# A change to a kernel

A Trainium2 kernel in Tile. Each change is traced through the code before it is run; then its result is given, and at the end why.

## The inputs

From the reference program:

~~~python
D_MODEL = 1024
BATCH = 1
SEQ = 512
DEPTH = 1
MEM_LEN = 256
RET_HEADS = 4
RET_HEAD_DIM = 128
RET_WIDTH = RET_HEADS * RET_HEAD_DIM
DIFF_HEADS = 4
DIFF_HALF_DIM = 64
DIFF_V_DIM = 2 * DIFF_HALF_DIM
DIFF_WIDTH = DIFF_HEADS * DIFF_V_DIM
MIX_WIDTH = RET_WIDTH + DIFF_WIDTH
IN_COLS = 4 * RET_WIDTH + 3 * DIFF_WIDTH
MEM_HEADS = 4
MEM_HEAD_DIM = D_MODEL // MEM_HEADS
D_FF = 2816
CHUNK = 128
Q_BLOCK = 128
EPS = 1e-6
NEG_BIG = -1e30
NEG_INF = -1e30
BIG = 1e30
NSA_HEADS = 16
NSA_GROUPS = 4
NSA_HPG = NSA_HEADS // NSA_GROUPS
NSA_DH = 64
NSA_SCALE = NSA_DH ** -0.5
CMP_BLOCK = 32
CMP_STRIDE = 16
CMP_HIDDEN = 128
SEL_BLOCK = 64
SEL_TOPK = 16
N_LOCAL_FORCED = 2
WINDOW = 512
SEL_QBLOCK = 32
WIN_QBLOCK = 128
ML_HEADS = 4
ML_DH = 128
ML_CHUNK = 64
CONV_WIDTH = 4
MEM_DH = 128
MEM_SCALE = MEM_DH ** -0.5
D_FF_2 = -(-8 * D_MODEL // (3 * 256)) * 256
N_BRANCH = 3
NSA_Q = NSA_HEADS * NSA_DH
NSA_KV = NSA_GROUPS * NSA_DH
ML_W = ML_HEADS * ML_DH
def setup_inputs(seed=0):
    out = dict(first_inputs(seed))
    for name, value in second_inputs(seed + 1).items():
        if name != "x":
            out[name + "_2"] = value
    return out
def setup_inputs(seed=0):
    import zlib
    import numpy as np
    out = dict(_drawn_inputs(seed))
    spreads = {}
    factors = {'norm_ffn1': 3.304,
     'ret_norm': 5.545,
     'diff_q_norm': 4.184,
     'diff_k_norm': 4.155,
     'diff_norm': 3.497,
     'norm_mem_q': 8.0,
     'norm_mem_kv': 8.0,
     'mem_q_norm': 8.0,
     'mem_k_norm': 8.0,
     'norm_ffn2': 6.054,
     'cmp_pe_k_2': 64.0,
     'ml_conv_b_2': 28.545,
     'g_mem_2': 5.377,
     'cmp_w1_k_2': 5.018,
     'cmp_w2_k_2': 5.064,
     'cmp_pe_v_2': 8.0,
     'ml_head_g_2': 8.0}
    for name, (base, spread) in spreads.items():
        noise = np.random.default_rng([zlib.crc32(name.encode()), seed]).standard_normal(out[name].shape)
        drawn = base * np.exp(spread * noise) if base else spread * noise
        out[name] = __import__('jax').numpy.asarray(drawn.astype(out[name].dtype))
    for name, factor in factors.items():
        out[name] = (out[name] * factor).astype(out[name].dtype)
    return out
~~~

## The kernel

This version passes the check below. Parts that the changes do not touch are left out, as marked.

~~~python
import math
from contextlib import ExitStack
import concourse.bass as bass
import concourse.tile as tile
from concourse import mybir
from concourse._compat import with_exitstack
F32 = mybir.dt.float32
F32R = mybir.dt.float32r
BF16 = mybir.dt.bfloat16
AF = mybir.ActivationFunctionType
ALU = mybir.AluOpType
AX = mybir.AxisListType
P = 128
S = 512
NT = S // P
D = 1024
KD = D // P
FF = 2816
NF = FF // P
EPS = 1e-6
GAINS = ["norm_ffn1", "norm_mix", "norm_mem_q", "norm_mem_kv", "norm_ffn2", "norm_out",
         "g_pre_mix_2", "g_mem_2", "g_post_mix_2", "g_pre_ffn_2", "g_post_ffn_2"]
# ... lines 23 to 26 left out
class Ctx:
    def __init__(self, ctx, tc, aps):
        self.tc = tc
        self.nc = tc.nc
        self.a = aps
# ... lines 32 to 39 stand in the diff
        self.hv = None
        self.qv = None
    def nm(self, s):
        self.n += 1
        return f"{s}_{self.n}"
    def q(self, shape, dt=F32):
        return self.qp.tile(shape, dt, tag="q", name=self.nm("q"))
    def b(self, shape=(P, 512), dt=F32):
        return self.bp.tile(list(shape), dt, tag="b", name=self.nm("b"))
    def half(self, dt=F32):
        if self.hv is None or self.hv[1] != dt:
            self.hv = (self.q([P, 2, 512], dt), dt)
            return self.hv[0][:, 0, :]
        t = self.hv[0][:, 1, :]
        self.hv = None
        return t
# ... lines 56 to 69 left out
    def ps(self, shape=(P, 512)):
        return self.psp.tile(list(shape), F32, tag="ps", name=self.nm("ps"))
    def copy_hi(self, out, in_, gain=None):
        if gain is None:
            return self.nc.scalar.copy(out, in_)
        return self.nc.scalar.mul(out, in_, gain)
    def lo(self, out, in_, hi, gain=None):
        if gain is None:
            return self.nc.vector.tensor_sub(out, in_, hi.bitcast(F32))
        return self.nc.vector.scalar_tensor_tensor(out, in_, gain, hi.bitcast(F32), op0=ALU.mult, op1=ALU.subtract)
    def split(self, hi, lo, in_, gain=None, pin=False):
        a = self.copy_hi(hi, in_, gain)
        b = self.lo(lo, in_, hi, gain)
# ... lines 83 to 98 stand in the diff
        self.order = []
        self.raw = {}
        self.hl = {}
# ... lines 102 to 110 stand in the diff
            n = 1
            for v in src.shape[1:]:
                n *= v
# ... lines 114 to 126 stand in the diff
                h = k.q([P, n], F32R)
                l = k.q([P, n], F32R)
                k.split(h, l, t)
                self.hl[self.ns] = (h, l)
            else:
                self.hl[self.ns] = (t, None)
# ... lines 133 to 138 stand in the diff
        for n in range(2):
# ... lines 140 to 146 stand in the diff
                k.nc.sync.dma_start(x[d], xT[d])
            for n in range(2):
                k.nc.sync.dma_start(raw[n][:, c], self.order[n][1][:, c])
            if d == 0:
                k.nc.sync.dma_start(gains, k.a["gains"])
            else:
                k.nc.sync.dma_start(x[d], xT[d])
            k.nc.sync.dma_start(x[d + 1], xT[d + 1])
# ... lines 155 to 162 stand in the diff
        self.n += 1
        return r
class Norm:
    def __init__(self, k, cols=S, scale=None):
        self.k, self.cols, self.scale = k, cols, scale
        self.acc = k.b([P, cols])
        self.first = True
    def add_fast(self, x):
        k = self.k
        t = self.acc if self.first else k.b([P, self.cols])
        k.nc.scalar.activation(t, x, AF.Square)
        if not self.first:
            k.nc.vector.tensor_add(self.acc, self.acc, t)
        self.first = False
    def add(self, x, gain=None):
        k = self.k
        t = self.acc if self.first else k.b([P, self.cols])
        if gain is None:
            k.nc.gpsimd.tensor_tensor(t, x, x, op=ALU.mult)
        else:
            k.nc.scalar.activation(t, x, AF.Square, scale=gain)
        if not self.first:
            k.nc.gpsimd.tensor_tensor(self.acc, self.acc, t, op=ALU.add)
        self.first = False
    def sums(self):
        k = self.k
        nt = self.cols // P
        p = k.ps([P, nt])
        for t in range(nt):
            k.mm(p[:, t : t + 1], self.acc[:, t * P : (t + 1) * P], k.ones[:, 0:1], True, True)
        return p
    def finish(self, out_t=None, out_b=None):
        k = self.k
        nt = self.cols // P
        p = self.sums()
        v = k.small([P, nt], "nv")
        k.nc.vector.tensor_scalar(v, p, 1.0 / D, EPS, op0=ALU.mult, op1=ALU.add)
        r = k.small([P, nt], "nr") if out_t is None else out_t
        k.rsqrt(r, v)
        return lambda: k.bcast(r, nt, out_b)
# ... lines 203 to 205 left out
def _bcast(k, r, nt, out=None):
    dg = k.b([P, nt, P])
    for t in range(nt):
        k.nc.vector.tensor_scalar(dg[:, t, :], k.ident, r[:, t : t + 1], None, op0=ALU.mult)
    p = k.ps([P, nt * P])
    for t in range(nt):
        k.mm(p[:, t * P : (t + 1) * P], k.ones, dg[:, t, :], True, True)
    o = k.b([P, nt * P]) if out is None else out
    k.nc.scalar.copy(o, p)
    return o
Ctx.rsqrt = _rsqrt
Ctx.bcast = _bcast
# ... lines 218 to 268 stand in the diff
                w = k.W.next((key, d, f // 8))
            c = f % 8
            k.mm3(p, w[0][:, c * P : (c + 1) * P], w[1][:, c * P : (c + 1) * P],
                  g[f][:, 0, :], g[f][:, 1, :], f == 0, f == NF - 1)
        yield d, p
def next_x(k, x, xs, d, gain, norm, pin=False):
    t = k.q([P, 2, S], F32R)
# ... lines 276 to 281 stand in the diff
        debt += c * rate
        while debt > 0 and fill is not None:
            f = next(fill, None)
            if f is None:
                fill = None
# ... lines 287 to 292 stand in the diff
        nonlocal first
        if first is not None:
            r = first()
            first = r if callable(r) else None
    def flush():
        while pend:
            pend.pop(0)()
    for si, (kind, key, take) in enumerate(specs):
        if kind == "T":
            w = k.W.next(key)
            n = xs[0].shape[-1]
            p = k.ps([P, n])
            for kk in range(KD):
                k.mm3(p, w[0][:, kk * P : (kk + 1) * P], w[1][:, kk * P : (kk + 1) * P],
                      xs[kk][:, 0, :], xs[kk][:, 1, :], kk == 0, kk == KD - 1)
                if si == 1 and kk in (1, 4):
# ... lines 309 to 313 left out
        else:
            n = xs[0].shape[-1] // P
            ps = [k.ps() for _ in range(n)]
            for s in range(4):
                w = k.W.next(key + (s,))
                for j in range(2):
                    kk = 2 * s + j
# ... lines 321 to 344 left out
class Mixer:
    def __init__(self, k):
        self.k = k
    def order(self, W, a):
# ... lines 349 to 372 left out
    def head_specs(self, rt):
# ... lines 374 to 376 left out
        def norm(lst):
            def take(p, t):
                z = k.b()
                nc.scalar.mul(z, p, rt[:, t : t + 1])
                sq = k.b()
                head_norm(k, z, z, 64, 8, sq)
                lst.append(z)
            return take
        def vals(lst):
            def take(p, t):
                if t % 2 == 0:
                    lst.append(k.q([P, 2, 512]))
                nc.scalar.mul(lst[-1][:, t % 2, :], p, rt[:, t : t + 1])
            return take
        return norm(self.qz), norm(self.kz), vals(self.v), vals(self.rv)
    def q_stack(self):
        k, nc = self.k, self.k.nc
        self.Q = []
        for h in range(4):
# ... lines 396 to 399 left out
            g0, g1 = self.qg[0:64], self.qg[64:128]
# ... lines 401 to 423 left out
    def attention(self, cat):
# ... lines 425 to 487 left out
        steps = [(h, i) for h in range(4) for i in range(NT)]
# ... lines 489 to 511 left out
    def ret_specs(self, rb):
        k, nc = self.k, self.k.nc
        self.rq, self.rk, self.rg = [], [], []
        def tr(lst):
            def take(p):
                t = k.half()
                nc.vector.tensor_mul(t, p, rb)
                lst.append(t)
            return take
        def gate(p):
# ... lines 522 to 588 left out
class Memory:
    M = 256
    def __init__(self, k, src, gain):
        nc = k.nc
        self.k = k
        self.xs, self.norm = [], None
        self.rt = None
        norm = Norm(k, self.M)
        for d in range(0, KD, 2):
            raw = k.b([P, 2, self.M])
# ... lines 599 to 604 left out
        self.norm = norm
    def finish(self, tag):
        k = self.k
        self.rt = k.const([P, 2], "rt_" + tag)
        self.rb = k.b([P, self.M])
        return self.norm.finish(self.rt, self.rb)
class MemAttn:
    def __init__(self, k):
        self.k = k
        self.kz = [[], []]
        self.K, self.V = [], {}
# ... lines 616 to 624 left out
    def kv(self, mem):
        k, nc = self.k, self.k.nc
        def keys(c):
            def take(p, t):
                z = k.b()
                nc.scalar.mul(z, p, mem.rt[:, t : t + 1])
                sq = k.b()
                head_norm(k, z, z, 256, 2, sq)
                self.kz[c].append(z)
            return take
        def vals(c):
            def take(p, t):
                v = k.q([P, 2, 512], F32R)
                k.split(v[:, 0, :], v[:, 1, :], p, mem.rt[:, t : t + 1])
                self.V[t, c] = v
# ... lines 640 to 661 left out
    def queries(self, c, rt):
        k, nc = self.k, self.k.nc
        self.qz = getattr(self, "qz", {})
        def take(p, t):
            z = k.half()
            nc.scalar.mul(z, p, rt[:, t : t + 1])
            sq = k.b()
            head_norm(k, z, z, 256, 2, sq)
            self.qz[c, t] = z
# ... lines 671 to 784 left out
class Mlstm:
    def __init__(self, k, rt, rb):
        self.k, self.rt, self.rb = k, rt, rb
        self.q, self.kk, self.v, self.o = [], [], [], []
        self.hg = k.const([P, 4], "hg")
        k.nc.vector.tensor_scalar(self.hg, k.vec["head_g"], 0.5, None, op0=ALU.mult)
    def conv(self, lst, base):
        k, nc = self.k, self.k.nc
        W = k.vec["conv_w"].rearrange("p (c j) -> p c j", j=4)
        def take(p):
            c = base + len(lst)
            z = k.b()
            nc.vector.tensor_mul(z, p, self.rb)
            y = k.half()
            nc.scalar.activation(y, z, AF.Identity, bias=k.vec["conv_b"][:, c : c + 1], scale=W[:, c, 3:4])
            for j in range(3):
                n = 3 - j
                nc.vector.scalar_tensor_tensor(y[:, n:], z[:, : S - n], W[:, c, j : j + 1], y[:, n:], op0=ALU.mult, op1=ALU.add)
            nc.scalar.activation(z, y, AF.Tanh, scale=0.5)
            nc.vector.scalar_tensor_tensor(y, z, 1.0, y, op0=ALU.add, op1=ALU.mult)
            lst.append(y)
# ... lines 806 to 817 left out
    def gates(self, p):
# ... lines 819 to 828 left out
        G = k.q([P, 2, S])
# ... lines 830 to 875 left out
    def core(self, y):
# ... lines 877 to 883 left out
        def A(h):
# ... lines 885 to 890 left out
            for j in range(NT):
                d = k.half()
                for i in range(j, NT):
                    src = dg[:, j, :] if i == j else pe[:, i * P : (i + 1) * P]
# ... lines 895 to 948 left out
def merge(k, b, xs, ys, rb, yd, prev):
# ... lines 950 to 955 left out
    for d in range(KD):
        w = k.W.next(("gm", b, d))
        p = k.ps()
        for kk in range(KD):
# ... lines 960 to 965 left out
        def gate(p=p, t=t):
# ... lines 967 to 971 left out
        for kk in range(n):
# ... lines 973 to 986 left out
def merge_last(k, ys, gd, prev, cat):
# ... lines 988 to 996 left out
    ps = {}
    def product(d, ks):
        if d not in ps:
            ps[d] = k.ps(), k.W.next(("proj", 0, d))
        p, w = ps[d]
        for kk in ks:
            k.mm3(p, w[0][:, kk * P : (kk + 1) * P], w[1][:, kk * P : (kk + 1) * P],
                  ys[kk][:, 0, :], ys[kk][:, 1, :], kk == 0, kk == n - 1)
# ... lines 1005 to 1020 left out
class Nsa:
# ... lines 1022 to 1028 left out
    def __init__(self, k, rt, rb):
        self.k, self.rt, self.rb = k, rt, rb
        self.V = [None] * NT
        self.Kg, self.Qg = {}, {}
        self.cz = {}
        self.at = (0, 0)
        self.done = 0
# ... lines 1036 to 1038 left out
    def take_v(self, p, t):
        k = self.k
        v = k.q([P, 2, 4, 2, 64], F32R)
        src = p.rearrange("p (b g d) -> p b g d", b=2, g=4)
# ... lines 1043 to 1046 left out
    def take_c(self, which, c):
        def take(p):
            k, nc = self.k, self.k.nc
            if c == 0:
                self.cz[which] = k.q([P, 4, 256])
            z = self.cz[which]
            for j in range(2):
                r = slice(64 * j, 64 * j + 64)
                for par in range(2):
                    nc.vector.tensor_mul(z[64 * par : 64 * par + 64, 2 * c + j, :], p[r, par::2], self.rb[r, par::2])
        return take
    def compress(self):
        k, nc = self.k, self.k.nc
        w1, acc = {}, {}
        for which in "kv":
# ... lines 1062 to 1064 left out
        for which in "kv":
            acc[which] = k.b([P, P])
            self.pe_sum(nc.gpsimd if which == "k" else nc.vector, which, w1[which], acc[which])
        for which in "kv":
# ... lines 1069 to 1074 left out
            pb = k.ps([P, 2])
# ... lines 1076 to 1105 left out
    def second(self, which, hid):
# ... lines 1107 to 1123 left out
    def take_k(self, g):
        def take(p):
            k, nc = self.k, self.k.nc
            z = k.b()
            nc.vector.tensor_mul(z, p, self.rb)
            kh = k.q([P, NT, 2, P], F32R)
            kl = k.q([P, NT, 2, P], F32R)
            for b in range(2):
                r, o = slice(64 * b, 64 * b + 64), slice(64 - 64 * b, 128 - 64 * b)
                v = z[r].rearrange("p (j t) -> p j t", j=NT)
                k.split(kh[r, :, b, :], kl[r, :, b, :], v)
                nc.gpsimd.tensor_copy(kh[o, :, b, :], kh[r, :, b, :].bitcast(F32))
                nc.gpsimd.tensor_copy(kl[o, :, b, :], kl[r, :, b, :].bitcast(F32))
            self.Kg[g] = (kh, kl)
        return take
    def take_q(self, g, c):
        def take(p):
# ... lines 1141 to 1203 left out
        self.gate = gq.rearrange("p t (h c) -> p t h c", c=3)
# ... lines 1205 to 1208 left out
    def attention(self, yd):
# ... lines 1210 to 1219 left out
        gate = self.gate
# ... lines 1221 to 1262 left out
        def out(g, i, o):
            t = k.b()
            nc.scalar.copy(t[0:64], o[64:128])
            y = ydst[g]
            ov = o[0:64].rearrange("p (c h t) -> p c h t", c=2, h=2)
            tv = t[0:64].rearrange("p (c h t) -> p c h t", c=2, h=2)
            for h in range(2):
                nc.vector.tensor_add(y[64 * h : 64 * h + 64, :, i * P : (i + 1) * P], ov[:, :, h, :], tv[:, :, h, :])
        steps = [(g, i) for g in range(4) for i in range(NT)]
        prs, outs = {}, {}
        queue = []
        def pv(n, j, b, t):
            g, i = steps[n]
            first = n not in outs
# ... lines 1277 to 1291 left out
        for n in range(len(steps) + 1):
# ... lines 1293 to 1300 left out
            if n > 0:
                g1, i1 = steps[n - 1]
# ... lines 1303 to 1338 left out
def out_proj(k, key, cat, kord):
    for d0 in range(0, KD, 2):
        ps = [k.ps(), k.ps()]
        ws = [k.W.next((key, d0)), k.W.next((key, d0 + 1))]
        n = len(kord)
        cuts = [(kord[:-1], (0, 1)), (kord[-1:], (0, 1))] if d0 == 0 else [(kord, (0,)), (kord, (1,))]
        for ks, ds in cuts:
            for d in ds:
                for kk in ks:
                    w = ws[d]
                    k.mm3(ps[d], w[0][:, kk * P : (kk + 1) * P], w[1][:, kk * P : (kk + 1) * P],
                          cat[kk][:, 0, :], cat[kk][:, 1, :], kk == kord[0], kk == kord[-1])
                if kord[-1] in ks and d0 > 0:
# ... lines 1352 to 1356 left out
def tile_block(ctx: ExitStack, tc: tile.TileContext, aps, out):
    nc = tc.nc
    k = Ctx(ctx, tc, aps)
    W = k.W = Stream(k)
    dr = ctx.enter_context(tc.tile_pool(name="dr", bufs=1, space=bass.MemoryType.DRAM))
    k.ones = k.const([P, P], "ones")
    nc.vector.memset(k.ones, 1.0)
# ... lines 1364 to 1375 stand in the diff
            if c is None:
                break
            ns -= c
    ffn_order(0, "ffn1_w1", "ffn1_w3", "ffn1_w2")
    Mixer(k).order(W, aps)
    MemAttn(k).order_kv(W, aps)
    for d in range(KD):
        W.add(("w_out", d), aps["w_out"][d])
    MemAttn(k).order_q(W, aps)
    for n in range(4):
        W.add(("k2", n), aps["w_k2"][n])
    for s in range(4):
        W.add(("v2", 0, s), aps["w_v2"][0][:, s * 1024 : (s + 1) * 1024])
    for d in range(KD):
        W.add(("mo", d), aps["mem_w_o"][d])
    ffn_order(1, "ffn2_w1", "ffn2_w3", "ffn2_w2")
    second_order(W, aps)
    gains = k.const([P, len(GAINS), KD], "gains")
    G = {n: gains[:, i, :] for i, n in enumerate(GAINS)}
    x = [k.half() for d in range(KD)]
    first = W.start(x, aps["xT"], gains)
    k.ident = k.const([P, P], "ident")
    nc.sync.dma_start(k.ident, aps["ident"])
    vecs = k.const([P, sum(w for _, w in VECS)], "vecs")
    nc.sync.dma_start(vecs, aps["vecs"])
    k.vec, o = {}, 0
# ... lines 1402 to 1414 stand in the diff
        next_x(k, x, xs, d, G["norm_mix"][:, d : d + 1], norm)
    M = Mixer(k)
    M.consts()
    rt = k.rt = k.const([P, NT], "rt")
    rb = k.rb = k.const([P, S], "rb")
    tq, tk, tv, trv = M.head_specs(rt)
    u = units(k, [("R", (n, 0), t) for n, t in (("dq", tq), ("dk", tk), ("dv", tv), ("rv", trv))], xs,
              lambda: norm.finish(rt, rb))
# ... lines 1423 to 1428 left out
    tq, tk, tg = M.ret_specs(rb)
# ... lines 1430 to 1439 left out
    xs, norm = [], Norm(k)
# ... lines 1441 to 1451 left out
    def take_k2(p):
        t = k.b([P, 256])
        nc.vector.tensor_mul(t, p, mem2.rb)
        nc.sync.dma_start(k2d[n2[0]], t)
        n2[0] += 1
    def take_v2(p, t):
        o = k.b()
        nc.scalar.mul(o, p, mem2.rt[:, t : t + 1])
        nc.sync.dma_start(v2d[t], o)
    fill = units(k, [("T", ("k2", n), take_k2) for n in range(4)] + [("R", ("v2", 0), take_v2)], mem2.xs,
                 lambda: mem2.finish("m2"))
    cat = [None] * KD
    def attn():
        yield from MA.attention([0, 1], cat)
        yield from MA.q_stack(1)
# ... lines 1467 to 1478 stand in the diff
    for d, p in ffn_down(k, "ffn2_w2", g):
        nc.vector.scalar_tensor_tensor(x[d], p, 0.5, x[d], op0=ALU.mult, op1=ALU.add)
        next_x(k, x, xs, d, gc[:, d : d + 1], norm)
        norm5.add(x[d], G["norm_out"][:, d : d + 1])
    run_all(second_mix(k, G, x, xs, norm, norm5, k2d, v2d, dr, out))
def second_order(W, a):
# ... lines 1485 to 1510 left out
            W.add(("nq", 2 * g + c), a["w_nq"][2 * g + c])
    for n in range(*Nsa.GATES[3:]):
        W.add(("gm0", n), a["w_gm"][n])
    for d in range(KD):
# ... lines 1515 to 1523 stand in the diff
    nc, W = k.nc, k.W
    rt, rb = k.rt, k.rb
    x5d = dr.tile([KD, P, S], F32, name="x5d")
    def first():
        pa, pb = norm.sums(), norm5.sums()
        v = k.small([P, NT], "nv")
        r4 = k.small([P, NT], "r4")
        nc.vector.tensor_scalar(v, pa, 1.0 / D, EPS, op0=ALU.mult, op1=ALU.add)
        k.rsqrt(r4, v)
        v5 = k.small([P, NT], "v5")
        nc.vector.tensor_mul(v5, pb, r4)
        nc.vector.tensor_mul(v5, v5, r4)
        nc.vector.tensor_scalar(v5, v5, 1.0 / D, EPS, op0=ALU.mult, op1=ALU.add)
        k.rsqrt(rt, v5)
        nc.vector.tensor_mul(rt, rt, r4)
        def second():
            k.bcast(rt, NT, rb)
            r4b = k.bcast(r4, NT)
            for d in range(KD):
                nc.vector.scalar_tensor_tensor(x[d], x[d], G["norm_out"][:, d : d + 1], r4b, op0=ALU.mult, op1=ALU.mult)
                nc.sync.dma_start(x5d[d], x[d])
# ... lines 1545 to 1553 left out
    ns = Nsa(k, rt, rb)
    yield from units(k, [("T", ("q2", h), take_q2) for h in range(4)] + [("R", ("mlv", 0), ml.take_v)], xs, first)
    x.clear()
    for h in range(0, 4, 2):
        t2 = k.q([P, 2, 2, 256], F32R)
        for j in range(2):
            raw = k.b([P, 256])
# ... lines 1561 to 1563 left out
    for t in range(2):
        raw = k.b()
# ... lines 1566 to 1588 left out
    def take_gate(d):
        def take(p):
            t = k.b()
            nc.vector.tensor_mul(t, p, rb)
            nc.scalar.activation(t, t, AF.Tanh, scale=0.5)
            nc.sync.dma_start(gd[d], t)
# ... lines 1595 to 1606 left out
    def fill2():
        for g in range(4):
            u = units(k, [("T", ("gm0", n), take_gate(n)) for n in range(*ns.GATES[g : g + 2])], xs)
            yield from part(u, ns.TP * 650)
            yield from ns.compressed_t(g)
            yield from u
            if g < 3:
                yield lambda: ns.at >= (g, ns.FROM)
                yield from ns.group(g + 1, xs)
        xs.clear()
        for c in range(3):
            yield lambda: ns.done > c
            load_y(c)
            yield 2000
    yield from weave2(ns.attention(ynd), fill2(), ns.rate)
    load_y(3)
    cat = []
    yield from merge_last(k, ys, gd, Yd[1], cat)
    del ys
    for d in range(KD):
# ... lines 1627 to 1633 stand in the diff
    halves = (slice(0, 256), slice(256, 512))
    yw = [[], []]
    pns = [Norm(k, 256), Norm(k, 256)]
    def product(h, d):
        p = k.ps([P, 256])
        w, c = ws[d], halves[h]
        for kk in range(KD):
            k.mm3(p, w[0][:, kk * P : (kk + 1) * P], w[1][:, kk * P : (kk + 1) * P],
                  cat[kk][:, 0, c], cat[kk][:, 1, c], kk == 0, kk == KD - 1)
        t = k.quarter()
        yw[h].append(t)
        nc.scalar.copy(t, p)
        pns[h].add_fast(t)
    def resid(h):
        last = pns[h].finish()
        return lambda: resid2(h, last())
    def resid2(h, pb):
        c = halves[h]
        norm = Norm(k, 256)
        for d in range(KD):
# ... lines 1654 to 1660 stand in the diff
        product(0, d)
    product(1, 0)
    last = resid(0)
    product(1, 1)
    last()
    for d in range(2, KD):
        product(1, d)
    del ws
    cat.clear()
    def finish():
        last = [n.finish(None, rbf[:, c]) for n, c in norms]
        def second():
            for f in last:
# ... lines 1674 to 1681 stand in the diff
    for t in range(NT):
        o = k.q([P, 2, S])
        for c in range(2):
            p = k.ps()
            for d in range(4):
                k.tr(p[:, d * P : (d + 1) * P], x[4 * c + d][:, t * P : (t + 1) * P])
            nc.scalar.copy(o[:, c, :], p)
        xt.append(o)
    x.clear()
    ffn_out(k, "down", g, xt, gb, out)
def ffn_out(k, key, g, xt, gb, out):
    nc = k.nc
    last = 6
    ps = [[k.ps(), k.ps()] for t in range(NT)]
    def chunk(t, f, w, cs=(0, 1)):
# ... lines 1697 to 1706 stand in the diff
            for j, w in enumerate(ws):
                chunk(t, NF - last + j, w, cs)
        ss = k.small([P, 2], "os")
        ys = []
        for c in range(2):
# ... lines 1712 to 1714 left out
            ys.append(y)
# ... lines 1716 to 1719 left out
        for c, y in enumerate(ys):
            nc.vector.scalar_tensor_tensor(y, y, r, xt[t][:, c, :], op0=ALU.mult, op1=ALU.add)
            (nc.sync, nc.scalar)[c].dma_start(out[t][:, c * 512 : (c + 1) * 512], y)
def weave2(main, fill, rate):
    debt, gate = 0.0, None
    def step():
# ... lines 1726 to 1728 left out
        gate = None
# ... lines 1730 to 1732 left out
        elif callable(f):
            gate = f
# ... lines 1735 to 1751 left out
    while True:
        f = step()
        if f is None:
            break
        yield f
    assert fill is None
def _stat(w):
    import numpy as np
    K, N = w.shape
    return np.ascontiguousarray(w.reshape(K // P, P, N // P, P).transpose(2, 1, 0, 3)).reshape(N // P, P, K)
def _mov(w):
    import numpy as np
    K, N = w.shape
    return np.ascontiguousarray(w.reshape(K // P, P, N // 512, 512).transpose(2, 1, 0, 3)).reshape(N // 512, P, K * 4)
def _host(inputs):
    import numpy as np
    i = {n: np.asarray(v) for n, v in inputs.items()}
    o = {}
# ... lines 1770 to 1777 stand in the diff
    o["w_out"] = _stat(i["w_out"][0])
    o["w_mk"], o["w_mv"] = _mov(i["mem_w_kv"][0][:, :D]), _mov(i["mem_w_kv"][0][:, D:])
    o["w_mq"], o["mem_w_o"] = _mov(i["mem_w_q"][0]), _stat(i["mem_w_o"][0])
# ... lines 1781 to 1787 stand in the diff
    c = lambda j, a, b: w[:, off[j] + a : off[j] + b]
    o["w_q2"] = _stat(c(6, 0, 512))
    o["w_mlv"] = _mov(c(3, 1024, 1536))
    o["w_nv"] = _mov(np.concatenate([c(1, 768, 1024), c(1, 1280, 1536)], axis=1))
    o["w_mlqk"] = _stat(c(3, 0, 1024))
    z = lambda n: np.zeros((D, n), np.float32)
    o["w_gt"] = _stat(np.concatenate([c(4, 0, 4), z(28), c(4, 4, 8), z(28), c(2, 0, 48), z(16)], axis=1))
    o["w_mlo"] = _stat(c(5, 0, 512))
    o["w_nck"], o["w_ncv"] = _stat(c(1, 0, 256)), _stat(c(1, 256, 512))
    o["w_nk"] = _stat(np.concatenate([c(1, b + 64 * g, b + 64 * g + 64) for g in range(4) for b in (512, 1024)], axis=1))
    o["w_nq"] = _stat(c(0, 0, 1024))
    o["w_gm"] = _stat(c(7, 0, 3072))
    for n in ("w_proj_nsa", "w_proj_ml", "w_proj_mem", "w_out", "w_ffn_in"):
        o[n if n != "w_out" else "w_out_2"] = _stat(i[n + "_2"][0])
    o["w_ffn_down"] = i["w_ffn_down_2"][0].reshape(NF, P, D)
# ... lines 1803 to 1830 left out
def kernel(**inputs):
# ... lines 1832 to 1836 left out
    arrays, aps = {}, {}
    for name, a in host.items():
        arrays[f"in_{name}_dram"] = a
        aps[name] = nc.dram_tensor(f"in_{name}_dram", a.shape, mybir.dt.from_np(a.dtype), kind="ExternalInput").ap()
# ... lines 1841 to 1846 left out
~~~

## The check

Each version is built for the chip and then run in the instruction-level simulator with its race detector on. The run must end, and the outputs must be finite and agree with the reference within bounds. A version can fail by a data race, a semaphore race, a deadlock, NaN or inf, wrong values, a read of memory that it has not written, or a refusal by the build. The simulator fills memory that was never written with NaN and refuses most reads of bytes that still belong to an earlier tile. Tile gives a tile its slot at its first write; tiles of one tag take their slots in the order in which the code first writes them, while other ready work may be reordered; a deadlock over slots is found when the kernel is built. The race detector takes semaphore waits and drains, with what follows from them, as order. Queue order serves between TensorE's matmuls and transposes, except in the row-tile case below; on another engine it does not order a compute instruction's write after an earlier compute instruction's read, whatever the distance. It also counts as data races, when nothing orders them, two engines on one PSUM bank and 32-partition quadrant, reads included; two matmuls from different row tiles of one tiling mode into one bank and quadrant; and two Pool instructions in which different Q7 cores both read or both write the same 16 partitions, the cores being counted from each operand's start partition. A wait on an engine's compute instruction covers its earlier compute instructions. Most reads of SBUF or PSUM bytes last written under another tensor's name are refused, padding included.

## Change 1, to the kernel above

~~~diff
--- before.py
+++ after.py
@@ -32,8 +32,8 @@
         pool = lambda name, bufs, **kw: ctx.enter_context(tc.tile_pool(name=name, bufs=bufs, **kw))
         self.cp = pool("cp", 1)
         self.rawp = pool("raw", Stream.RAW)
-        self.qp = pool("q", 41)
-        self.bp = pool("b", 8)
+        self.qp = pool("q", 38)
+        self.bp = pool("b", 10)
         self.sp = pool("sm", 4)
         self.psp = pool("ps", 8, space=bass.MemoryType.PSUM)
         self.n = 0
@@ -83,16 +83,20 @@
         if pin:
             self.tc.keep_in_program_order(a)
             self.tc.keep_in_program_order(b)
-    def mm(self, out, a, b, start, stop):
-        return self.nc.tensor.matmul(out, a, b, start=start, stop=stop)
+    def mm(self, out, a, b, start, stop, skip=False):
+        return self.nc.tensor.matmul(out, a, b, start=start, stop=stop, skip_group_check=skip)
     def tr(self, out, in_, n=P):
         return self.nc.tensor.transpose(out, in_, self.ident[:n, :n])
     def mm3(self, out, ah, al, bh, bl, start, stop):
         self.mm(out, ah, bh, start, False)
         self.mm(out, ah, bl, False, False)
         self.mm(out, al, bh, False, stop)
+    def mm3s(self, out, ah, al, bh, bl, start, stop):
+        self.mm(out, ah, bh, start, False, True)
+        self.mm(out, ah, bl, False, False, True)
+        self.mm(out, al, bh, False, stop, True)
 class Stream:
-    RAW = 4
+    RAW = 6
     AHEAD = 4
     def __init__(self, k):
         self.k = k
@@ -102,9 +106,13 @@
         self.nd = 0
         self.ns = 0
         self.n = 0
+        self.nsum = 0
+        self.pairs = {}
     def add(self, key, src, split=True):
         self.order.append((key, src, split))
     def _dma(self):
+        while self.nd < len(self.order) and self.order[self.nd][1] is None:
+            self.nd += 1
         if self.nd < len(self.order):
             key, src, _ = self.order[self.nd]
             k = self.k
@@ -114,13 +122,22 @@
             t = k.rawp.tile([P, n], F32, tag="raw", name=k.nm("raw"))
             k.nc.sync.dma_start(t, src)
             self.raw[self.nd] = t
+            split = self.order[self.nd][2]
+            if isinstance(split, tuple) and split[2] == 0:
+                split[0][split[1]] = [t]
             self.nd += 1
     def _split(self):
         if self.ns < len(self.order):
             k = self.k
+            key, src, split = self.order[self.ns]
+            if isinstance(split, tuple) and split[2] != 0:
+                self.hl[self.ns] = self._pair_split(self.ns)
+                self.ns += 1
+                if split[2] == "a22":
+                    self._dma()
+                return
             if self.ns >= self.nd:
                 self._dma()
-            key, src, split = self.order[self.ns]
             t = self.raw.pop(self.ns)
             if split:
                 n = t.shape[1]
@@ -133,6 +150,39 @@
             self.ns += 1
             if split:
                 self._dma()
+    def _sums(self, n):
+        k, nc = self.k, self.k.nc
+        _, _, split = self.order[n]
+        if not isinstance(split, tuple) or split[2] not in ("s12", "s34"):
+            return
+        d, key, what = split
+        if what == "s12":
+            while n >= self.nd:
+                self._dma()
+            d[key].append(self.raw.pop(n))
+        f1, f2 = (t.rearrange("p (k c) -> p k c", c=P) for t in d[key][:2])
+        t = k.q([P, 2, 4, P])
+        eng = nc.gpsimd
+        if what == "s12":
+            eng.tensor_tensor(t[:, 0], f2[:, 0::2], f2[:, 1::2], op=ALU.add)
+            eng.tensor_tensor(t[:, 1], t[:, 0], f1[:, 0::2], op=ALU.subtract)
+        else:
+            eng.tensor_tensor(t[:, 0], f1[:, 0::2], f2[:, 0::2], op=ALU.subtract)
+            eng.tensor_tensor(t[:, 1], f1[:, 1::2], d[key][2][:, 1], op=ALU.subtract)
+        d[key].append(t)
+    def _pair_split(self, n):
+        k = self.k
+        d, key, what = self.order[n][2]
+        if what == "a22":
+            f2 = d[key][1].rearrange("p (k c) -> p k c", c=P)
+            t = k.q([P, 2, 4, P], F32R)
+            k.split(t[:, 0], t[:, 1], f2[:, 1::2])
+            del d[key]
+            return t[:, 0], t[:, 1]
+        t = d[key][2 if what == "s12" else 3].rearrange("p a k c -> p (a k c)")
+        h, l = k.q([P, 1024], F32R), k.q([P, 1024], F32R)
+        k.split(h, l, t)
+        return h, l
     def start(self, x, xT, gains):
         k = self.k
         raw, hl = [], []
@@ -140,7 +190,9 @@
             raw.append(k.rawp.tile([P, 1024], F32, tag="raw", name=k.nm("raw")))
             hl.append((k.q([P, 1024], F32R), k.q([P, 1024], F32R)))
             self.hl[n] = hl[n]
-        self.nd = self.ns = 2
+            d, key, _ = self.order[n][2]
+            d[key] = [raw[n]]
+        self.nd = self.ns = self.nsum = 2
         for d in range(0, KD, 2):
             c = slice(d * P, (d + 2) * P)
             if d == 0:
@@ -155,8 +207,12 @@
         self._dma()
         return [lambda c=slice(d * P, (d + 2) * P): [k.split(hl[n][0][:, c], hl[n][1][:, c], raw[n][:, c], pin=True) for n in range(2)]
                 for d in range(0, KD, 2)]
+    SUMS = 2
     def next(self, key):
         while self.ns <= min(self.n + self.AHEAD, len(self.order) - 1):
+            while self.nsum <= min(self.ns + self.SUMS, len(self.order) - 1):
+                self._sums(self.nsum)
+                self.nsum += 1
             self._split()
         assert self.order[self.n][0] == key, (key, self.order[self.n][0])
         r = self.hl.pop(self.n)
@@ -218,51 +274,193 @@
 def run_all(gen):
     for _ in gen:
         pass
-def ffn_up(k, keys, xs, finish, halves=None):
-    nc = k.nc
-    g = []
-    rb = None
-    def evac(pa, pb):
-        h = k.b()
-        nc.vector.tensor_mul(h, pa, rb)
-        nc.scalar.activation(h, h, AF.Silu)
-        u = k.b()
-        nc.vector.tensor_mul(u, pb, rb)
-        nc.vector.tensor_mul(u, u, h)
-        t = k.q([P, 2, S], F32R)
-        k.split(t[:, 0, :], t[:, 1, :], u)
-        g.append(t)
-    def pair(f):
-        return [(k.ps(), k.W.next((key, f))) for key in keys]
-    def product(ps, c=slice(0, S)):
-        for kk in range(KD):
-            for p, w in ps:
-                k.mm3(p[:, c], w[0][:, kk * P : (kk + 1) * P], w[1][:, kk * P : (kk + 1) * P],
-                      xs[kk][:, 0, c], xs[kk][:, 1, c], kk == 0, kk == KD - 1)
-    ps = pair(0)
-    if halves is None:
-        product(ps)
+class Operands:
+    H = 256
+    def __init__(self, k):
+        self.k = k
+        self.b1, self.b2, self.th, self.tl = [], [], [], []
+    def gained(self, x, g):
+        o = self.k.b()
+        self.k.nc.scalar.mul(o, x, g)
+        return o
+    def first(self, x1, x2, g1, g2):
+        k, c = self.k, slice(0, self.H)
+        b1, b2 = k.half(F32R).rearrange("p (s t) -> p s t", s=2), k.q([P, 2, S], F32R)
+        k.split(b1[:, 0], b1[:, 1], x1[:, c], g1)
+        k.split(b2[:, 0, c], b2[:, 1, c], x2[:, c], g2)
+        self.b1.append(b1)
+        self.b2.append(b2)
+    def second(self, j, x1, x2, g1, g2):
+        k = self.k
+        z1, z2 = self.gained(x1, g1), self.gained(x2, g2)
+        c = slice(self.H, S)
+        k.split(self.b2[j][:, 0, c], self.b2[j][:, 1, c], z2[:, c])
+        self.sums(z1, z2)
+    def both(self, x1, x2, g1, g2):
+        k = self.k
+        z1, z2 = self.gained(x1, g1), self.gained(x2, g2)
+        b1, b2 = k.half(F32R).rearrange("p (s t) -> p s t", s=2), k.q([P, 2, S], F32R)
+        k.split(b1[:, 0], b1[:, 1], z1[:, : self.H])
+        k.split(b2[:, 0], b2[:, 1], z2)
+        self.b1.append(b1)
+        self.b2.append(b2)
+        self.sums(z1, z2)
+    def sums(self, z1, z2):
+        k, nc, H = self.k, self.k.nc, self.H
+        t = k.q([P, 4, H])
+        nc.vector.tensor_sub(t[:, 1], z2[:, H:], z1[:, H:])
+        nc.vector.tensor_add(t[:, 0], z1[:, :H], t[:, 1])
+        nc.vector.tensor_sub(t[:, 2:4], z2.rearrange("p (c t) -> p c t", c=2), t[:, 0:1].to_broadcast([P, 2, H]))
+        h, l = k.q([P, 4, H], F32R), k.q([P, 4, H], F32R)
+        k.split(h, l, t)
+        self.th.append(h)
+        self.tl.append(l)
+    def of(self, name, j):
+        if name == "b11":
+            return self.b1[j][:, 0], self.b1[j][:, 1]
+        if name in ("b21", "b22"):
+            c = slice(0, self.H) if name == "b21" else slice(self.H, S)
+            return self.b2[j][:, 0, c], self.b2[j][:, 1, c]
+        i = ("t2", "t3", "t4", "t1").index(name)
+        return self.th[j][:, i], self.tl[j][:, i]
+def up_steps(n, early):
+    if early:
+        o = [(0, 1), (0, 2), (1, 1), (1, 2), (0, 6), (0, 5), (0, 7), (1, 6), (0, 4), (0, 3), (1, 5), (1, 7)]
     else:
-        ps += pair(1)
-        for n, m in enumerate(ps):
-            if n in (1, 2):
-                halves = halves()
-            product([m], slice(0, 256))
-        product(ps, slice(256, 512))
-    for f in range(len(ps) // 2, NF):
-        more = pair(f)
-        for n, m in enumerate(more):
-            product([m])
-            if n == 0 and rb is None:
-                last = finish()
-        if rb is None:
-            rb = last()
-        ps += more
-        while len(ps) > 0:
-            evac(ps.pop(0)[0], ps.pop(0)[0])
-    return g
+        o = [(0, 1), (0, 2), (0, 6), (0, 5), (0, 7)]
+    for i in range(2 if early else 1, n):
+        o += [(i, 1), (i - 1, 4), (i - 1, 3), (i, 2), (i, 6), (i, 5), (i, 7)]
+    return o + [(n - 1, 4), (n - 1, 3)]
+class UpPairs:
+    LEFT = {1: ("f1", 0), 2: ("f1", 1), 3: ("s34", 1), 4: ("a22", 0), 5: ("s12", 0), 6: ("s12", 1), 7: ("s34", 0)}
+    RIGHT = {1: "b11", 2: "b21", 3: "b22", 4: "t4", 5: "t1", 6: "t2", 7: "t3"}
+    def __init__(self, k, keys, ops, finish, halves=None):
+        self.k, self.keys, self.ops = k, keys, ops
+        self.finish, self.halves = finish, halves
+        self.w, self.bank, self.c = {}, {}, {}
+        self.rb = None
+        self.g = [k.half() if n is None else None for n in range(NF)]
+    def weights(self, n, what):
+        if (n, what) not in self.w:
+            self.w[n, what] = [self.k.W.next((key, n, what)) for key in self.keys]
+        return self.w[n, what]
+    def product(self, n, num, bank, first, ks=None):
+        k = self.k
+        what, at = self.LEFT[num]
+        ws = self.weights(n, what)
+        for m in range(2):
+            h, l = ws[m]
+            for j in range(KD // 2) if ks is None else ks:
+                if what == "f1":
+                    c = slice((2 * j + at) * P, (2 * j + at + 1) * P)
+                    wh, wl = h[:, c], l[:, c]
+                elif what == "a22":
+                    wh, wl = h[:, j], l[:, j]
+                else:
+                    c = slice((4 * at + j) * P, (4 * at + j + 1) * P)
+                    wh, wl = h[:, c], l[:, c]
+                bh, bl = self.ops.of(self.RIGHT[num], j)
+                k.mm3s(bank[:, m], wh, wl, bh, bl, first and m == 0 and j == 0, j == KD // 2 - 1)
+    def copy(self, bank):
+        z = self.k.b([P, 2, 256])
+        self.k.nc.scalar.copy(z, bank)
+        return z
+    def out(self, f, half, z, src):
+        k, nc = self.k, self.k.nc
+        c = slice(256 * half, 256 * half + 256)
+        nc.vector.tensor_mul(z, src, self.rb[:, c].unsqueeze(1).to_broadcast([P, 2, 256]))
+        nc.scalar.activation(z[:, 0], z[:, 0], AF.Silu)
+        if self.g[f] is None:
+            self.g[f] = k.half()
+        nc.gpsimd.tensor_tensor(self.g[f][:, c], z[:, 0], z[:, 1], op=ALU.mult)
+    def take(self, n, num):
+        k, nc = self.k, self.k.nc
+        b, c = self.bank, self.c
+        if num in (1, 6, 7):
+            c[n, num] = self.copy(b[n, "x"])
+        if num == 2:
+            z = c.pop((n, 1))
+            nc.vector.tensor_add(z, z, b[n, "z"])
+            c[n, 11] = z
+            del b[n, "z"]
+        if num == 7:
+            z = c.pop((n, 7))
+            nc.vector.tensor_add(z, z, b[n, "y"])
+            self.out(2 * n + 1, 1, z, z)
+        if num == 4:
+            self.out(2 * n + 1, 0, k.b([P, 2, 256]), b.pop((n, "x")))
+        if num == 3:
+            z = c.pop((n, 6))
+            nc.vector.tensor_add(z, z, b.pop((n, "y")))
+            self.out(2 * n, 1, z, z)
+    def run(self):
+        k = self.k
+        steps = up_steps(NF // 2, self.halves is not None)
+        last = None
+        held = []
+        halves = self.halves
+        skip = 0
+        for i, (n, num) in enumerate(steps):
+            if skip:
+                skip -= 1
+                continue
+            which = {1: "x", 6: "x", 7: "x", 4: "x", 5: "y", 3: "y", 2: "z"}[num]
+            first = num in (1, 5, 2)
+            if first:
+                self.bank[n, which] = k.ps([P, 2, 256])
+            if i == 0:
+                self.bank[n, "z"] = k.ps([P, 2, 256])
+                for j in range(KD // 2):
+                    self.product(n, 1, self.bank[n, "x"], True, [j])
+                    self.product(n, 2, self.bank[n, "z"], True, [j])
+                    if halves is not None and j == 1:
+                        halves = halves()
+                self.take(n, 1)
+                self.take(n, 2)
+                skip = 1
+            else:
+                self.product(n, num, self.bank[n, which], first)
+                if (n, num) == (1, 1) and halves is not None:
+                    halves = halves()
+                self.take(n, num)
+            if (n, num) == (0, 6):
+                last = self.finish()
+            if (n, num) == (0, 5):
+                self.rb = last()
+            if self.rb is not None:
+                for m in [m for m in (0, 1) if (m, 11) in self.c] if n <= 1 else [n]:
+                    if (m, 11) in self.c:
+                        z = self.c.pop((m, 11))
+                        self.out(2 * m, 0, z, z)
+            if num == 4:
+                self.w.pop((n, "a22"))
+            if num == 3:
+                self.w.pop((n, "s34"))
+            if num == 5:
+                self.w.pop((n, "s12"))
+            if num == 2 or i == 0:
+                self.w.pop((n, "f1"))
+        return self.g
+def split_g(k, g, f):
+    t = k.q([P, 2, S], F32R)
+    k.split(t[:, 0, :], t[:, 1, :], g[f])
+    g[f] = t
 def ffn_down(k, key, g):
-    for d in range(KD):
+    ps = [k.ps() for _ in range(4)]
+    for f in range(NF):
+        if f == 0:
+            split_g(k, g, 0)
+        if f + 1 < NF:
+            split_g(k, g, f + 1)
+        if f % 2 == 0:
+            w = k.W.next((key, "a", f // 2))
+        for d in range(4):
+            c = slice((f % 2) * 512 + d * P, (f % 2) * 512 + (d + 1) * P)
+            k.mm3(ps[d], w[0][:, c], w[1][:, c], g[f][:, 0, :], g[f][:, 1, :], f == 0, f == NF - 1)
+    for d in range(4):
+        yield d, ps[d]
+    del ps
+    for d in range(4, KD):
         p = k.ps()
         for f in range(NF):
             if f % 8 == 0:
@@ -276,6 +474,10 @@
     k.split(t[:, 0, :], t[:, 1, :], x[d], gain, pin)
     xs.append(t)
     norm.add(x[d])
+def next_pair(x, ops, d, gain, norm):
+    ops.both(x[d], x[d + 1], gain[:, d : d + 1], gain[:, d + 1 : d + 2])
+    norm.add(x[d])
+    norm.add(x[d + 1])
 def weave(main, fill, rate):
     debt = 0.0
     for c in main:
@@ -287,6 +489,18 @@
                 break
             debt -= f
     return fill
+def up_order(W, keys, srcs, early):
+    seen = set()
+    for n in range(NF // 2):
+        W.pairs[n, keys] = {}
+    for n, num in up_steps(NF // 2, early):
+        what = UpPairs.LEFT[num][0]
+        if (n, what) in seen:
+            continue
+        seen.add((n, what))
+        for key, src in zip(keys, srcs):
+            raw = {"f1": lambda: src[2 * n], "s12": lambda: src[2 * n + 1]}.get(what, lambda: None)()
+            W.order.append(((key, n, what), raw, (W.pairs[n, keys], key, 0 if what == "f1" else what)))
 def units(k, specs, xs, first=None):
     pend = []
     def begin():
@@ -1364,12 +1578,12 @@
     k.mhalf = k.const([P, 16], "mhalf")
     nc.gpsimd.memset(k.mhalf, -0.5)
     def ffn_order(n, gate, up, down):
-        for f in range(NF):
-            W.add((gate, f), aps[gate][f])
-            W.add((up, f), aps[up][f])
-        for d in range(KD):
+        up_order(W, (gate, up), (aps[gate], aps[up]), False)
+        for f in range(NF // 2):
+            W.add((down, "a", f), aps[down + "a"][f])
+        for d in range(4, KD):
             for c in range(3):
-                W.add((down, d, c), aps[down][d][:, c * 1024 : min(FF, (c + 1) * 1024)])
+                W.add((down, d, c), aps[down][d - 4][:, c * 1024 : min(FF, (c + 1) * 1024)])
     def go(gen, ns):
         while ns > 0:
             c = next(gen, None)
@@ -1402,13 +1616,16 @@
     for n, w in VECS:
         k.vec[n] = vecs[:, o : o + w]
         o += w
-    xs, norm = [], Norm(k)
+    ops, norm = Operands(k), Norm(k)
+    for d in range(0, KD, 2):
+        first[d // 2]()
+        next_pair(x, ops, d, G["norm_ffn1"], norm)
+    x.clear()
+    g = UpPairs(k, ("ffn1_w1", "ffn1_w3"), ops, norm.finish).run()
+    del ops
     for d in range(KD):
-        if d % 2 == 0:
-            first[d // 2]()
-        next_x(k, x, xs, d, G["norm_ffn1"][:, d : d + 1], norm, True)
-    g = ffn_up(k, ("ffn1_w1", "ffn1_w3"), xs, norm.finish)
-    del xs
+        x.append(k.half())
+        nc.scalar.dma_start(x[d], aps["xT"][d])
     xs, norm = [], Norm(k)
     for d, p in ffn_down(k, "ffn1_w2", g):
         nc.vector.scalar_tensor_tensor(x[d], p, 0.5, x[d], op0=ALU.mult, op1=ALU.add)
@@ -1467,12 +1684,19 @@
         yield from MA.attention([2, 3], cat)
     run_all(weave(attn(), fill, RATES["mem"]) or ())
     del mem2
-    xs, norm = [], Norm(k)
+    ops, norm = Operands(k), Norm(k)
+    x3d = dr.tile([KD, P, S], F32, name="x3d")
     for d, p in out_proj(k, "mo", cat, list(range(KD))):
         nc.vector.tensor_add(x[d], p, x[d])
-        next_x(k, x, xs, d, G["norm_ffn2"][:, d : d + 1], norm)
-    g = ffn_up(k, ("ffn2_w1", "ffn2_w3"), xs, norm.finish)
-    del xs
+        if d % 2 == 1:
+            next_pair(x, ops, d - 1, G["norm_ffn2"], norm)
+        nc.scalar.dma_start(x3d[d], x[d])
+    x.clear()
+    g = UpPairs(k, ("ffn2_w1", "ffn2_w3"), ops, norm.finish).run()
+    del ops
+    for d in range(KD):
+        x.append(k.half())
+        nc.scalar.dma_start(x[d], x3d[d])
     gc = k.const([P, KD], "gc")
     nc.vector.tensor_mul(gc, G["norm_out"], G["g_pre_mix_2"])
     xs, norm, norm5 = [], Norm(k), Norm(k)
@@ -1515,9 +1739,7 @@
         W.add(("proj", 0, d), a["w_proj_nsa"][d])
     for d in range(KD):
         W.add(("wo2", d), a["w_out_2"][d])
-    for f in range(NF):
-        W.add(("gate", f), a["w_ffn_in"][f])
-        W.add(("up", f), a["w_ffn_in"][NF + f])
+    up_order(W, ("gate", "up"), (a["w_ffn_in"][0:NF], a["w_ffn_in"][NF : 2 * NF]), True)
     for f in range(NF):
         W.add(("down", f), a["w_ffn_down"][f])
 def second_mix(k, G, x, xs, norm, norm5, k2d, v2d, dr, out):
@@ -1627,7 +1849,7 @@
         t = k.half()
         nc.sync.dma_start(t, x5d[d])
         x.append(t)
-    xs = [k.q([P, 2, S], F32R) for d in range(KD)]
+    ops = Operands(k)
     rbf = k.rb
     norms = []
     ws = [k.W.next(("wo2", d)) for d in range(KD)]
@@ -1654,7 +1876,10 @@
             y = yw[h][d]
             nc.vector.scalar_tensor_tensor(y, y, G["g_post_mix_2"][:, d : d + 1], pb, op0=ALU.mult, op1=ALU.mult)
             nc.vector.tensor_add(x[d][:, c], x[d][:, c], y)
-            k.split(xs[d][:, 0, c], xs[d][:, 1, c], x[d][:, c], G["g_pre_ffn_2"][:, d : d + 1])
+            if d % 2 == 1:
+                g = G["g_pre_ffn_2"]
+                a = (x[d - 1], x[d], g[:, d - 1 : d], g[:, d : d + 1])
+                ops.first(*a) if h == 0 else ops.second(d // 2, *a)
             norm.add(x[d][:, c])
         norms.append((norm, c))
     for d in range(KD):
@@ -1674,8 +1899,8 @@
                 f()
             return rbf
         return second
-    g = ffn_up(k, ("gate", "up"), xs, finish, lambda: resid(1))
-    xs.clear()
+    g = UpPairs(k, ("gate", "up"), ops, finish, lambda: resid(1)).run()
+    del ops
     gb = k.q([P, 2, S])
     nc.sync.dma_start(gb, k.a["g_post_rows"])
     xt = []
@@ -1697,10 +1922,14 @@
         for c in cs:
             k.mm3(ps[t][c], g[f][:, 0, t * P : (t + 1) * P], g[f][:, 1, t * P : (t + 1) * P],
                   w[0][:, c * 512 : (c + 1) * 512], w[1][:, c * 512 : (c + 1) * 512], f == 0, f == NF - 1)
+    split_g(k, g, 0)
     for f in range(NF - last):
+        split_g(k, g, f + 1)
         w = k.W.next((key, f))
         for t in range(NT):
             chunk(t, f, w)
+    for f in range(NF - last + 1, NF):
+        split_g(k, g, f)
     ws = [k.W.next((key, f)) for f in range(NF - last, NF)]
     for t in range(NT):
         for cs in ((0, 1),) if t < NT - 1 else ((0,), (1,)):
@@ -1770,8 +1999,11 @@
     o["xT"] = np.ascontiguousarray(i["x"][0].T).reshape(KD, P, S)
     o["gains"] = np.stack([i[n][0].reshape(KD, P).T for n in GAINS], axis=1)
     o["ident"] = np.eye(P, dtype=np.float32)
-    for n in ("ffn1_w1", "ffn1_w3", "ffn1_w2"):
+    for n in ("ffn1_w1", "ffn1_w3"):
         o[n] = _stat(i[n][0])
+    for n in ("ffn1_w2", "ffn2_w2"):
+        o[n + "a"] = np.ascontiguousarray(i[n][0][:, :512].reshape(NF // 2, 2, P, 512).transpose(0, 2, 1, 3)).reshape(NF // 2, P, 1024)
+        o[n] = _stat(i[n][0][:, 512:])
     w = i["w_in"][0]
     for j, n in enumerate(("rq", "rk", "rv", "rg", "dq", "dk", "dv")):
         o["w_" + n] = (_stat if n in ("rq", "rk", "rg") else _mov)(w[:, j * 512 : (j + 1) * 512])
@@ -1781,7 +2013,7 @@
     o["w_k2"], o["w_v2"] = _stat(i["w_mem_kv_2"][0][:, :512]), _mov(i["w_mem_kv_2"][0][:, 512:])
     memT = lambda m: m[0].T.reshape(KD // 2, 2, P, 256).transpose(0, 2, 1, 3)
     o["memT"], o["mem2T"] = memT(i["mem"]), memT(i["mem_2"])
-    for n in ("ffn2_w1", "ffn2_w3", "ffn2_w2"):
+    for n in ("ffn2_w1", "ffn2_w3"):
         o[n] = _stat(i[n][0])
     w = i["w_in_2"][0]
     off = np.cumsum([0, 1024, 1536, 48, 1536, 8, 512, 512, 3072])
~~~

### Trace

1. Hunks in order.
- Pools: tag `q` goes from 41 to 38 slots, tag `b` from 8 to 10.
- `mm`/`mm3s` gain a skip flag. `Stream.RAW` goes from 4 to 6.
- Stream entries may carry no source. `_sums` writes a `q` tile on Pool, `_pair_split` writes `q` tiles, and `SUMS = 2` runs sums ahead of splits.
- `ffn_up` is replaced by `Operands`, `up_steps` and `UpPairs` (`ps` banks x, y, z; `q` tiles b1, b2, t, th, tl, g).
- `ffn_down` has four accumulators first and `split_g`.
- `next_pair` and `up_order` are new, and the three weight orders are rewritten.
- ffn1 and ffn2 drop x and reload it, ffn2 through DRAM tile `x3d`.
- The tail uses `ops.first`/`ops.second` in place of `xs`. `ffn_out` calls `split_g`.
- Host arrays `ffn1_w2a`, `ffn2_w2a` and column-sliced `w2` are new.

2. Space. A `q` slot is 4096 bytes ([P, 2, 512] fp32), `b` 2048, `raw` 4096. The change is -3*4096 + 2*2048 + 2*4096 = 0 bytes, so the total does not move.

3. Is the seven-product algebra right? `t[:, 1]` is b22-b12 = T3 and `t[:, 0]` is b11+T3 = T2. `t[:, 2:4]` is b21-T2 = -T4 and b22-T2 = T1. On the left, S1 = a21+a22, S2 = S1-a11, S3 = a11-a21, S4 = a12-S2. Bank x collects P1, then P6, P7 and P4 (the sign is already in T4). Bank y collects P5, then P3. Output (2n+1, second half) is U3+P5, (2n, second half) is U2+P5+P3, (2n+1, first half) is U3 plus the signed P4, and (2n, first half) is P1+P2. All four match. Names and indices agree through `("t2", "t3", "t4", "t1").index(name)`.

4. Are two outputs in one bank safe with one start? `first and m == 0 and j == 0` starts once, for columns 0..255. The Trainium skill's PSUM page says a first matmul clears the written bits of the whole 2 KiB bank in its quadrants, so the m=1 columns are overwritten at their first write. Later products add without a start. Vector reads one PSUM operand at a time, and Pool's multiply sees only SBUF tiles z and g.

5. Step order in the early form: (0,1) with (0,2) interleaved, then (1,1), (1,2), (0,6), (0,5). `halves()` is called at j == 1 of the first trip, giving a closure, and after (1,1) that closure runs `resid2(1, ...)`, which fills `th`, `tl` and the second half of b2. Products 1 and 2 read only b11 and b21, first-half data, and (0,6) is the first reader of `th`. No unwritten read. `self.g = [k.half() if n is None ...]` looks odd but yields 22 Nones, and `out` allocates each on demand.

6. `b` slots at the worst early point of ffn1 and ffn2: acc, c(0,11), c(0,6), dg and rb, which is five of ten. In the middle: rb, c(i-1,6), c(i,1) and scratch. No cycle there.

7. `q` slots in ffn1. Ops hold 2+4+4+4 = 14. Near i = 10, g holds 10, s34(9) 4, f1(10) 4, a22(9) 2, s12(10) 4 and the s34 sums 2: 40 against 38. Is that a deadlock? Products (10,1), (9,4) and (9,3) read only tiles already written before the last s12 tile, so other ready work runs and frees a22(9) and s34(9). Over-commitment alone does not stop it.

8. `ffn_down`: 22 split g, 4 for x, up to 8 for xs, and weights. Product 7 needs only weights written before the blocked tile, so g can always drain. It moves on.

9. `raw` with six slots in the tail order: f1(0), f1(1) and s12(0) for two keys fill six. The next source is s12(1), which waits for f1(0)'s raws, freed by the s34(0) sums. Those need `q` slots, not `raw` ones.

10. The tail before the first wo2 evacuation. `ws = [k.W.next(("wo2", d)) for d in range(KD)]` takes all eight weights first. Tiles written by then:
- `cat`: 8, read as `cat[kk][:, 0, c]` and `cat[kk][:, 1, c]`, so hi and lo of 512 columns, one full slot each.
- x: 8 halves, at least 4 slots.
- wo2 `h` and `l`: 16.
- At `next(("wo2", 7))` the loop reaches `self.n + 4`. By `up_steps(..., early)` these entries are f1(0) gate and up, f1(1) gate and up: 8 tiles.
- `_sums` reaches `self.ns + 2`, which is the s12(0) gate and up entries: 2 tiles, from `t = k.q([P, 2, 4, P])`.
The sum is 8+4+16+8+2 = 38, exactly the pool.

11. Which of these can be freed before the next `q` first write? The next one is `t = k.quarter()` in `product(0, 0)`, filled by `nc.scalar.copy(t, p)`. The body of `quarter` is left out. It is taken as a `q` tile cut in four, since up to ten 1 KiB pieces live together and cannot sit in the few `b` slots otherwise.
- `cat` and every wo2 pair are read again by `product(1, d)`.
- x is read by `resid2` and by the transposes later.
- f1(0) and f1(1) meet `b11`, a `q` tile first written in `resid2(0, ...)`, after the quarters.
- The s12 sums are read by splits into later `q` tiles and by the s34 sums, also later.

12. Could `product(1, 0)` run ahead and free `ws[0]`? `product(0, 0)` to `product(0, 7)` take eight `ps` slots in code order, and each is evacuated only into a quarter. `product(1, 0)` needs a ninth bank. With no quarter none is released, so wo2 pair 0 stays held. The first quarter needs a 39th slot, and everything that would release one stands behind it.

13. Cross-check against the earlier version: 8+4+16 plus four gate/up splits of 2 gives 36 of 41, which leaves five for quarters. The new order adds two sum tiles while three slots are removed. That accounts for the loss of all slack.

14. The other places: `x3d` is written for each d by `nc.scalar.dma_start(x3d[d], x[d])` before its reload, and Tile orders it. `aps[down][d - 4]` fits the four blocks of `w2[:, 512:]`. The attention phases also lose three slots, but their lines are left out and nothing is claimed about them.

15. Weighing: the arithmetic, PSUM flags and reads hold. The only fault found is the slot cycle at the wo2 products, met when the kernel is built, on every schedule because first writes of a tag keep code order. It misses by a single slot, and `quarter` is unseen, so some doubt stays. The forecast is a deadlock over `q` slots.

Verdict before the run: it deadlocks (chance of passing: 25 in 100).

### Result

The version deadlocked.

~~~text
DeadlockException: Deadlock detected!
Tile raw_3127_17458 (needed by I-17459, InstDMACopy from kernel.py::123) is waiting for a slot of tag 'raw' of pool 'raw' (bufs=6); all of that tag's slots are held by raw_3107_17416, raw_3110_17422, raw_3113_17428, raw_3116_17434, raw_3119_17440, raw_3123_17449.
Tile q_3143_17660 (needed by I-17661, InstTensorCopy from kernel.py::1867) is waiting for a slot of tag 'q' of pool 'q' (bufs=38); all of that tag's slots are held by q_2895_16526, q_3054_17140, q_3057_17155, q_3064_17195, q_3071_17235, q_3078_17275, q_3082_17283, q_3083_17284, q_3085_17315, q_3089_17323, q_3090_17324, q_3092_17355, q_3094_17359, q_3095_17360, q_3097_17391, q_3098_17395, q_3099_17398, q_3100_17401, q_3101_17404, q_3102_17406, q_3103_17407, q_3105_17412, q_3106_17413, q_3108_17418, q_3109_17419, q_3111_17424, q_3112_17425, q_3114_17430, q_3115_17431, q_3117_17436, q_3118_17437, [cut]
If the tiles on a line above must be live at the same time, raise bufs= for their tag or give some of them another tag.
  line 2074, in kernel: with tile.TileContext(nc) as tc:
~~~

## Trying a fix

Steps 10 to 12 found this cycle. The `q` line's `q_3143_17660`, needed at `kernel.py::1867`, is a quarter waiting for one of 38 slots (list cut). The `raw` line's six raws await the `s34` sums behind it. A repair must place quarters before the last lookahead tiles.

~~~diff
--- before.py
+++ after.py
@@ -1853,5 +1853,5 @@
     rbf = k.rb
     norms = []
-    ws = [k.W.next(("wo2", d)) for d in range(KD)]
+    ws = []
     halves = (slice(0, 256), slice(256, 512))
     yw = [[], []]
@@ -1884,4 +1884,5 @@
         norms.append((norm, c))
     for d in range(KD):
+        ws.append(k.W.next(("wo2", d)))
         product(0, d)
     product(1, 0)
~~~

The last f1(1) pair and its sum now come after `product(0, 6)`. A quarter tile opened there likely meets 8 `cat`, 4 x, 16 wo2, 6 f1, 1 sum and 2 older quarter tiles: 37, so it is the 38th. Then second-half products free wo2 pairs. Pool sizes and arithmetic stay. The risk is a later `q` or `b` cycle in the tail `UpPairs`, where x, `Operands` and growing g crowd the weights, or a wrong value never yet run. Chance of passing: 70 in 100.

The patched version passed the check.

The pass confirms that the patched version builds and agrees in simulation; it was not run on a chip. The patch cures the fault by spreading lookahead over the products, giving up the early last f1(1) split and s12(0) sum. "Six raws await the `s34` sums" omits the a22 splits that the two s12(0) raws need. "A repair must place" is too strong: more room could serve. The forecast's slot total partly guessed at `quarter`. `ffn_out` also collects weights in one list, unchanged.

## Why change 1 failed

The deciding rule, stated under The check, is that tiles of one tag are first written in code order. Lookahead tiles whose readers come after `resid2(0, ...)` therefore take slots ahead of the quarters that `resid2` needs. The kernel before the change also took all wo2 weights first, but it had 41 `q` slots and no sums, which left room.

On a chip. The build stops while the instructions are being ordered, so no program exists and nothing reaches a chip.

The trace in hindsight. Steps 10 to 12 decided it, and their cycle over `q` slots stands, though at a later quarter tile than they name. Step 10, "exactly the pool", likely leaves out `q_2895`, making 39 before the first new quarter tile. Step 12, "With no quarter none is released, so wo2 pair 0 stays held", is likely false: `q_3143_17660` comes 202 ids after `raw_3127_17458`, and a product issues 24 matmuls. Code order thus likely puts the blocked write in `product(0, 6)`. Pair 0 seems absent from the holders: likely `product(1, 0)` ran early and freed two slots. Step 12's "The first quarter needs a 39th slot" is likely false too: the first two quarters likely went into room left in `q_3101`, and one new quarter tile was written before `q_3143`. Step 13's "36 of 41, which leaves five for quarters" likely leaves out a partly filled tile like `q_2895` too, so its slack is likely one too large. Step 11's "taken as a `q` tile" was a guess about the left-out `quarter`; the message confirms the tag. Step 9's six raws and the s12(1) waiter match the message. Step 7's 40 against 38 was not what stopped the build, and the patched version passed with 38 slots.

To carry over. When a change adds lookahead tiles or removes slots, count every tile of the tag that is live at a phase change, lookahead for the next phase and leftover partial tiles included, against the next first write. A full pool deadlocks only if every release of a slot waits, directly or through other tiles, for that write.
